# A change to a kernel

A Trainium2 kernel in raw Bass. Each change is traced through the code before it is run; then its result is given, and at the end why.

## The inputs

From the reference program:

~~~python
D_MODEL = 1024
BATCH = 1
SEQ = 1024
DEPTH = 1
DEC_BATCH = 8
DEC_SEQ = 1
PAST_LEN = 4096
PAGE_SIZE = 128
N_META = 16
SSD_HEADS = 8
SSD_HEAD_DIM = 64
SSD_WIDTH = SSD_HEADS * SSD_HEAD_DIM
SSD_GROUPS = 2
D_STATE = 64
CONV_W = 4
CONV_DIM = SSD_WIDTH + 2 * SSD_GROUPS * D_STATE
SSD_CHUNK = 128
MLA_HEADS = 8
QK_NOPE = 64
QK_ROPE = 32
QK_DIM = QK_NOPE + QK_ROPE
V_DIM = 64
MLA_WIDTH = MLA_HEADS * V_DIM
Q_LORA = 384
KV_LORA = 256
ROPE_THETA = 10000.0
Q_BLOCK = 128
ATTN_SCALE = QK_DIM ** -0.5
D_FF = -(-8 * D_MODEL // (3 * 256)) * 256
EPS = 1e-6
IN_COLS = SSD_WIDTH + CONV_DIM + SSD_HEADS + Q_LORA + KV_LORA + QK_ROPE
IN_SPLITS = (SSD_WIDTH, SSD_WIDTH + CONV_DIM, SSD_WIDTH + CONV_DIM + SSD_HEADS,
             SSD_WIDTH + CONV_DIM + SSD_HEADS + Q_LORA, IN_COLS - QK_ROPE)
kernel_name = 'hybrid_ssd_mla_meta_decoder_step'
~~~

The reference program's inputs, by name, type and shape:

~~~text
x_prompt: float32 [1, 1024, 1024]
x_sample: float32 [8, 1, 1024]
cache_kv_latent: float32 [1, 320, 128, 256]
cache_k_rope: float32 [1, 320, 128, 32]
state_conv: float32 [1, 8, 3, 768]
state_ssm: float32 [1, 8, 8, 64, 64]
page_table: int32 [8, 32]
meta_tokens: float32 [16, 1024]
attn_norm_g: float32 [1, 1024]
w_in: float32 [1, 1024, 1960]
conv_w: float32 [1, 4, 768]
conv_b: float32 [1, 768]
dt_bias: float32 [1, 8]
a_log: float32 [1, 8]
d_skip: float32 [1, 8]
ssd_norm_g: float32 [1, 512]
q_norm_g: float32 [1, 384]
w_uq: float32 [1, 384, 768]
kv_norm_g: float32 [1, 256]
w_ukv: float32 [1, 256, 1024]
q_head_g_nope: float32 [1, 64]
q_head_g_rope: float32 [1, 16]
k_head_g_nope: float32 [1, 64]
k_head_g_rope: float32 [1, 16]
mla_out_g: float32 [1, 512]
w_out: float32 [1, 1024, 1024]
ffn_norm_g: float32 [1, 1024]
w_gate: float32 [1, 1024, 2816]
w_up: float32 [1, 1024, 2816]
w_down: float32 [1, 2816, 1024]
~~~

## The kernel

This version passes the check below. Parts that the changes do not touch are left out, as marked.

~~~python
import math
from contextlib import ExitStack
import concourse.bass as bass
from concourse import mybir
F32 = mybir.dt.float32
F32R = mybir.dt.float32r
I32 = mybir.dt.int32
ALU = mybir.AluOpType
ACT = mybir.ActivationFunctionType
AXX = mybir.AxisListType.X
RMAX = bass.bass_isa.ReduceOp.max
ds = bass.ds
P = 128
D = 1024
KD = D // P
META = 16
SEQ = 1024
T = META + SEQ
NS = 8
TOK = T + NS
NT = SEQ // P
ODD = META + NS
SH, SP_, SN, SG = 8, 64, 64, 2
SW = SH * SP_
CONV = SW + 2 * SG * SN
CT = CONV // P
H, NOPE, ROPE, VD = 8, 64, 32, 64
# ... lines 28 to 39 left out
KM = (SW + H * VD) // P
# ... lines 41 to 46 left out
    def __init__(self, sem, name):
        self.sem, self.name, self.base, self.n, self.loop = sem, name, 0, 0, None
# ... lines 49 to 64 left out
def bc(ap, n, axis):
    shape = list(ap.shape)
    shape.insert(axis, n)
    return ap.unsqueeze(axis).to_broadcast(shape)
def by_head(ap, width):
    return ap.rearrange("p (h d) -> p h d", d=width)
def tiles_block(nc, a, s):
    ctx = ExitStack()
    sb = lambda name, shape: ctx.enter_context(nc.sbuf_tensor("t_" + name, shape, F32))
    sems = []
    def sem(name):
        sems.append(nc.alloc_semaphore("t_" + name))
        return sems[-1]
    ps = ctx.enter_context(nc.psum_tensor("t_ps", [P, 8, 512], F32))
# ... lines 79 to 90 left out
    ident = sb("ident", [P, P])
    upper = sb("upper", [P, P])
    ones = sb("ones", [P, P])
    mhalf = sb("mhalf", [P, 2 * H])
    eps = sb("eps", [P, 2 * H])
# ... lines 96 to 100 left out
    raw = [sb(f"raw{i}", [P, CT, 3 + P]) for i in range(2)]
# ... lines 102 to 147 left out
    weights = [sem(f"weights{i}") for i in range(KD)]
# ... lines 149 to 162 left out
    S = {n: sem(n) for n in names}
# ... lines 164 to 168 left out
    dve_steps = Steps(sem("dve_steps"), "dve")
    pool_steps = Steps(sem("pool_steps"), "pool")
    def out(ins, name):
        ins.then_inc(S[name], 1)
    def rows(t):
        return ODD if isinstance(t, int) and t == 0 else P
# ... lines 175 to 284 left out
    def _(pool):
        def rstd(dst, src):
            pool_steps(pool, pool.tensor_tensor(out=src, in0=src, in1=eps[0:src.shape[0], 0:src.shape[1]], op=ALU.add))
            return pool.tensor_tensor(out=dst, in0=src, in1=mhalf[0:src.shape[0], 0:src.shape[1]], op=ALU.pow)
# ... lines 289 to 293 left out
        pool_steps(pool, pool.affine_select(out=ident[:, :], in_=ident[:, :], compare_op=ALU.not_equal, fill=1.0,
                                            base=0, pattern=[[-1, P]], channel_multiplier=1))
# ... lines 296 to 322 left out
        def iteration(t, p, ahead):
            R = rows(t)
            C = META if R == ODD else P
# ... lines 326 to 375 left out
    def _(act):
# ... lines 377 to 433 left out
        def iteration(t, c, p, ahead, after_it):
            R = rows(t)
            C = META if R == ODD else P
# ... lines 437 to 473 left out
            up = ps[0:R, 6:8, :].rearrange("p b (h d) -> p b h d", d=NOPE + VD)
# ... lines 475 to 479 left out
            out(act.activation(junk_kr[0:R, :], kr[0:R, :], ACT.Square, scale=QK ** -0.5,
                               accum_out=stq[0:R, 4 * H:4 * H + 1]), "kr_squared")
# ... lines 482 to 486 left out
            for g in range(SG):
                w = SW // SG
                ins = act.activation(junk_y[0:C, g * w:(g + 1) * w], y[0:C, g * w:(g + 1) * w], ACT.Square,
                                     scale=w ** -0.5, accum_out=sty[0:C, g:g + 1])
# ... lines 491 to 511 left out
    def _(dve):
# ... lines 513 to 530 left out
        dve_steps(dve, dve.tensor_tensor(out=gqk[:, :], in0=gqk[:, :], in1=gk[:, :], op=ALU.mult))
# ... lines 532 to 534 left out
        def convolve(t, p):
            R = rows(t)
            odd = R == ODD
            C = META if odd else P
# ... lines 539 to 542 left out
            for kk in range(4):
                for j in range(CT):
                    parts = [(0, C, raw[p][:, j, kk:kk + C])]
                    if odd:
                        own = raw[p][:, j, 3 + META:3 + ODD] if kk == 3 else sT[:, j, 0:CW0].rearrange("p (b k) -> p b k", k=3)[:, :, kk]
# ... lines 548 to 560 left out
        def iteration(t, p, ahead, after_it):
            R = rows(t)
            odd = R == ODD
            C = META if odd else P
# ... lines 565 to 661 left out
    def _(pe):
# ... lines 663 to 700 left out
        def iteration(t, p, ahead, after_it):
            R = rows(t)
            C = META if R == ODD else P
# ... lines 704 to 808 left out
class Regions:
    def __init__(self, nc, ctx):
        arena = lambda name, size: Arena(nc, ctx, name, size)
        self.n_hi = arena("n_hi", KD * (SEQ + NS))
        self.n_lo = arena("n_lo", H * T)
        self.w_hi = arena("w_hi", KM * D)
        self.w_lo = arena("w_lo", H * T)
        self.rows = arena("rows", 2 * KD * P)
        sb = lambda name, shape: ctx.enter_context(nc.sbuf_tensor("r_" + name, shape, F32))
        self.mix_g, self.ffn_g, self.mhalf, self.eps = sb("mix_g", [P, KM]), sb("ffn_g", [P, KD]), sb("mhalf", [P, 2]), sb("eps", [P, 2])
        self.ident = self.w_lo.views(KM * D)("ident", [P, P])
class Arena:
    def __init__(self, nc, ctx, name, size):
        self.nc, self.size = nc, size
        ctx.enter_context(nc.sbuf_tensor("r_" + name, [P, size], F32))
        self.base = nc.sbuf_base - 4 * size
    def views(self, at=0):
        def view(name, shape, dt=F32):
            nonlocal at
            begin, at = at, at + (math.prod(shape[1:]) + 7) // 8 * 8
            assert at <= self.size, (name, at, self.size)
            return self.nc.alloc_sbuf_tensor_at(name, shape, dt, offset=self.base + 4 * begin)
        return view
class OutWeights:
    def __init__(self, nc, ctx, regions):
        sem = lambda name: ctx.enter_context(nc.semaphore("w_" + name))
        self.raw = regions.w_lo.views()("w_raw", [P, KM, D])
        self.hi, self.lo = regions.w_hi.views()("w_hi", [P, KM, D], F32R), regions.w_lo.views()("w_lo", [P, KM, D], F32R)
# ... lines 837 to 842 stand in the diff
    def load_rows(self, sp, s, i, t):
        R, row, att_row = (NS, T, SEQ) if t == 0 else (P, (t - 1) * P + META, (t - 1) * P)
        sp.dma_start(self.ys[i % 2][0:R, :], s["ys"][row:row + R, :]).then_inc(self.rows_loaded[i % 2], 16)
        sp.dma_start(self.at[i % 2][0:R, :], s["att"][att_row:att_row + R, :]).then_inc(self.rows_loaded[i % 2], 16)
    def high(self, act, k):
        act.activation(self.hi[:, k, :], self.raw[:, k, :], ACT.Copy).then_inc(self.hi_done, 1)
# ... lines 849 to 855 stand in the diff
        sem = lambda name: ctx.enter_context(nc.semaphore("p_" + name))
        self.a, self.s = a, s
        self.ids = sb("ids", [1, NS * NPG], I32)
        self.latn = [region.views()(f"p_latn{i}", [P, NPG, KL]) for i, region in enumerate((regions.w_hi, regions.n_hi))]
        self.krn = [sb(f"krn{i}", [P, NPG, ROPE]) for i in range(2)]
        self.wk = sb("wk", [P, 2, H * NOPE])
        self.qn = sb("qn", [NOPE, H, NS])
        self.qr = sb("qr", [P, H, NS])
        self.ids_loaded, self.w_loaded = sem("ids_loaded"), sem("w_loaded")
        self.lat_loaded = [[sem(f"lat_loaded{i}{g}") for g in range(NG)] for i in range(2)]
# ... lines 866 to 875 left out
    def load(self, sp, b, p):
        for pg in range(NPG):
            with sp.register(f"page{b}_{pg}") as reg:
                sp.reg_load(reg, self.ids[0:1, ds(b * NPG + pg, 1)])
                page = sp.snap(reg, min_val=0, max_val=self.a["cache_kv_latent"].shape[1] - 1)
                for dst, src in ((self.latn, "cache_kv_latent"), (self.krn, "cache_k_rope")):
                    sp.dma_start(dst[p][:, pg, :],
                                 self.a[src][0, ds(page, 1), :, :].rearrange("o t d -> (o t) d")).then_inc(
                                     self.lat_loaded[p][pg // GP], 16)
def attention_block(nc, s, pages, regions):
    ctx = ExitStack()
    sb = lambda name, shape, dt=F32: ctx.enter_context(nc.sbuf_tensor("a_" + name, shape, dt))
    sem = lambda name: ctx.enter_context(nc.semaphore("a_" + name))
    HT = 4
    QT = 32
# ... lines 891 to 896 left out
    K = len(units)
# ... lines 898 to 902 left out
    for t in range(NT):
        own = [n for n in range(K) if units[n][0] == t]
# ... lines 905 to 909 left out
    ps = ctx.enter_context(nc.psum_tensor("a_ps", [P, 8, 512], F32))
# ... lines 911 to 926 left out
    ident = sb("ident", [P, P])
    loaded = [sem(f"loaded{t}") for t in range(5)]
    load_of = [0, 1, 2, 3, 3] + [4] * (NT - 4)
    loads = [3 * 16 * load_of.count(i) for i in range(5)]
    consts, scores_ready, max_ready, exp_done = [
        sem(n) for n in ("consts", "scores_ready", "max_ready", "exp_done")]
    turned = [sem("turned_for_dve"), sem("turned_for_act")]
    copied = [sem("copied_by_dve"), sem("copied_by_act")]
    o_ready, att_done, att_stored = sem("o_ready"), sem("att_done"), sem("att_stored")
    oT_copied, back_ready = sem("oT_copied"), sem("back_ready")
    dve_steps = Steps(sem("dve_steps"), "attention dve")
    pool_steps = Steps(consts, "attention constants")
# ... lines 939 to 946 left out
    def places(n):
        t, heads = units[n]
        W = (t + 1) * P
# ... lines 950 to 965 left out
    def _(sp):
        for t in range(NT + 1):
            cols = slice(t * P, min(T, (t + 1) * P))
            n = cols.stop - cols.start
            sp.dma_start(k[:, :, cols], s["kT"][:, :, cols].rearrange("h d t -> d h t")).then_inc(loaded[load_of[t]], 16)
            sp.dma_start(q[:, :, cols], s["qT"][:, :, cols].rearrange("h d t -> d h t")).then_inc(loaded[load_of[t]], 16)
            sp.dma_start(v[0:n, t, :], s["v"][cols, :]).then_inc(loaded[load_of[t]], 16)
# ... lines 973 to 987 left out
    def _(pool):
        pool_steps(pool, pool.memset(ident[:, :], 0.0))
        pool_steps(pool, pool.affine_select(out=ident[:, :], in_=ident[:, :], compare_op=ALU.not_equal, fill=1.0,
                                            base=0, pattern=[[-1, P]], channel_multiplier=1))
        pool_steps(pool, pool.memset(mask[:, :], 0.0))
        pool_steps(pool, pool.affine_select(out=mask[:, :], in_=mask[:, :], compare_op=ALU.is_ge, fill=NEG,
                                            base=0, pattern=[[-1, P]], channel_multiplier=1))
        pool_steps(pool, pool.memset(tmask[:, :], 0.0))
        for j in range(HT):
            own = slice(j * QT, (j + 1) * QT)
# ... lines 998 to 1001 left out
    def _(dve):
        def maximum(n):
            m = mx[n % 4]
            dve.wait_ge(scores_ready, n + 1)
            if not is_tail(n):
# ... lines 1007 to 1012 left out
                own = src[:, :, W - P:W]
                dve_steps(dve, dve.tensor_tensor(out=own, in0=own, in1=bc(mask[:, :], nh, 1), op=ALU.add))
            else:
                nh = 1
                lo = 1536 * (n % 2)
                own = flat[:, lo + SEQ:lo + T]
# ... lines 1019 to 1029 left out
        def finish(j):
# ... lines 1031 to 1035 left out
            dve.tensor_tensor(out=by_head(att[:, t, cols], VD), in0=by_head(ps[:, BACK_BANK, 0:len(heads) * VD], VD),
                              in1=bc(l, VD, 2), op=ALU.mult).then_inc(att_done, 1)
        def finish_tail(n):
# ... lines 1039 to 1041 left out
            dve.wait_ge(o_ready, outputs_before(n) + 1)
# ... lines 1043 to 1056 left out
    def _(act):
        def exps(n):
# ... lines 1059 to 1065 left out
            else:
                u, lo = tails.index(n), 1536 * (n % 2)
                ins = act.activation(prob[n % 2][:, :], flat[:, lo:lo + T], ACT.Exp, bias=nmx[n % 4][:, 0:1], scale=SCALE,
                                     accum_out=ltail[:, u:u + 1])
            ins.then_inc(exp_done, 1)
        def copy_second(n):
            act.wait_ge(turned[1], n + 1)
            w = len(blocks_of(n)[1]) * P if not is_tail(n) else 4 * P
            act.activation(pt[1][pt_slot(n)][:, :, :].rearrange("p b r -> p (b r)")[:, 0:w], ps[:, 7, 0:w], ACT.Copy).then_inc(copied[1], 1)
        def keep_turned_output(j):
            w = len(heads_of(j)) // 2
            act.wait_ge(o_ready, outputs_before(jobs[j][-1]) + 1)
            if j >= 4:
                act.wait_ge(back_ready, j - 3)
            act.activation(oT[j % 4][:, 0:w, :], ps[:, O_BANK, 0:w * P].rearrange("p (w r) -> p w r", r=P),
                           ACT.Copy).then_inc(oT_copied, 1)
# ... lines 1082 to 1089 left out
    def _(pe):
        def scores(n):
            if n >= 2:
                pe.wait_ge(exp_done, n - 1)
            if not is_tail(n):
                t, heads = units[n]
                at, W = places(n)
                if n == first_unit[t]:
                    pe.wait_ge(loaded[load_of[t]], loads[load_of[t]])
# ... lines 1099 to 1103 left out
            else:
                u = tails.index(n)
                lo = 1536 * (n % 2)
                pe.wait_ge(loaded[load_of[NT]], loads[load_of[NT]])
# ... lines 1108 to 1191 left out
class Decode:
    def __init__(self, nc, ctx, a, s, ps, pages, regions):
        sem = lambda name: ctx.enter_context(nc.semaphore("s_" + name))
        tail = regions.n_lo.views()
        self.HP = HP = 32
        self.a, self.s, self.ps, self.latn, self.ident = a, s, ps, pages.latn, regions.ident
        self.prob = tail("s_b_prob", [P, NPG, HP])
        self.ssq = [tail(f"s_b_ssq{i}", [P, NPG, H]) for i in range(2)]
        self.sraw = [tail(f"s_b_sraw{i}", [P, NPG, H]) for i in range(2)]
        self.rs, self.krs = tail("s_b_rs", [P, NPG, H]), tail("s_b_krs", [P, NPG])
        self.scs = [tail(f"s_b_scs{i}", [P, P]) for i in range(2)]
        self.mxp, self.mx8, self.mxd = tail("s_b_mxp", [P, H]), tail("s_b_mx8", [H, 1]), tail("s_b_mxd", [H, H])
        self.lp, self.ol, self.oLT = tail("s_b_lp", [P, H]), tail("s_b_ol", [P, KL]), tail("s_b_oLT", [P, 2, H, NS])
        self.m_all, self.l_all = tail("s_b_m_all", [1, NS * H]), tail("s_b_l_all", [1, NS * H])
        self.ones8, self.ones, self.sel = tail("s_b_ones8", [H, P]), tail("s_b_ones", [P, 1]), tail("s_b_sel", [P, H])
        self.wv = tail("s_b_wv", [P, 2, H * VD])
        self.q1, self.k1 = tail("s_b_q1", [NS, H, QK]), tail("s_b_k1", [NS, H, QK])
        self.gq, self.gk = tail("s_b_gq", [NS, QK]), tail("s_b_gk", [NS, QK])
        self.v1, self.oup = tail("s_b_v1", [NS, H * VD]), tail("s_b_oup", [NS, H * VD])
        self.mg = tail("s_b_mg", [NS, 10, H])
        self.yn, self.zn = tail("s_b_yn", [NS, SW]), tail("s_b_zn", [NS, SW])
        self.new_loaded, self.ml_moved, self.stored = sem("new_loaded"), sem("ml_moved"), sem("stored")
        names = """consts wk_hi_done wk_lo_done h_done l_done sum_done ln_done wkT_ready wkT_copied qabs_ready qabs_copied qrope_copied qab_ready t_ready tc_ready
    tc_copied k_ready sq_done red_done sc_ready sc_copied scT_ready sraw_done krsq_done krs_done ssq_done rs_ready
    f2_done mxT_ready mxd_ready mxa_ready f3_done prob_ready lp_ready o_ready ol_copied oT_ready oT_copied up_ready
    merge_in merge_exp att_done
    dec_done xd_done u_done h1_done hc_done sy_done y_gated y_squared y_rstd y_normed m_saved""".split()
        self.S = {n: sem(n) for n in names}
        self.pool_steps, self.dve_steps = Steps(sem("pool_steps"), "samples pool"), Steps(sem("dve_steps"), "samples dve")
    def out(self, ins, name):
        ins.then_inc(self.S[name], 1)
# ... lines 1223 to 1244 left out
    def store(self, sp):
        sp.wait_ge(self.S["att_done"], 1)
        sp.dma_start(self.s["att"][SEQ:SEQ + NS, :], self.oup[:, :]).then_inc(self.stored, 16)
    def rstd(self, act, b, p):
        act.wait_ge(self.S["ssq_done"], b + 1)
        self.out(act.activation(self.rs[:, :, :], self.ssq[p][:, :, :], ACT.Ln), "ln_done")
        act.wait_ge(self.S["ln_done"], b + 1)
        self.out(act.activation(self.rs[:, :, :], self.rs[:, :, :], ACT.Exp, scale=-0.5), "rs_ready")
    def exponents(self, act, b, p):
        act.wait_ge(self.S["f3_done"], b + 1)
        act.wait_ge(self.S["o_ready"], b + 1)
        self.out(act.activation(self.prob[:, :, 0:H], self.sraw[p][:, :, :], ACT.Exp, scale=SCALE), "prob_ready")
    def save_ol(self, act, b):
        act.wait_ge(self.S["o_ready"], b + 2)
# ... lines 1259 to 1264 left out
        self.out(act.activation(pair, pair, ACT.Exp, scale=SCALE), "merge_exp")
# ... lines 1266 to 1270 left out
        S, ps, ssq, sraw, rs, steps = self.S, self.ps, self.ssq[p], self.sraw[p], self.rs, self.dve_steps
# ... lines 1272 to 1310 left out
    def merge(self, dve):
        S, steps, row = self.S, self.dve_steps, lambda i: self.mg[:, i, :]
# ... lines 1313 to 1323 left out
        dve.wait_ge(S["up_ready"], 1)
# ... lines 1325 to 1353 left out
    def up(self, pe):
# ... lines 1355 to 1361 left out
def samples_block(nc, a, s, pages, regions, weights, d):
    ctx = ExitStack()
    sb = lambda name, shape, dt=F32: ctx.enter_context(nc.sbuf_tensor("s_b_" + name, shape, dt))
    sem = lambda name: ctx.enter_context(nc.semaphore("s_" + name))
    HP = d.HP
    BH = NS * SH
    ps = d.ps
# ... lines 1369 to 1383 left out
    ident, mhalf, eps = regions.ident, regions.mhalf, regions.eps
# ... lines 1385 to 1393 left out
    S, pool_steps, dve_steps = d.S, d.pool_steps, d.dve_steps
# ... lines 1395 to 1401 left out
    def _(sp):
# ... lines 1403 to 1414 left out
        for m in range(1, NS // 2):
            for p in range(2):
                b = m * 2 + p
                sp.wait_ge(S["o_ready"], b)
                sp.wait_ge(ids_loaded, 16)
                pages.load(sp, b, p)
                if b == 2:
                    sp.wait_ge(S["sy_done"], 1)
                    sp.wait_ge(y_stored, 16)
                    for k in range(KM):
                        sp.dma_start(weights.raw[:, k, :], a["w_out"][0, k * P:(k + 1) * P, :]).then_inc(weights.loaded, 16)
                if b == 3:
# ... lines 1427 to 1429 left out
                    for k in range(KM):
                        src = a["ssd_norm_g"] if k < KM // 2 else a["mla_out_g"]
                        c = k % (KM // 2) * P
                        sp.dma_start(regions.mix_g[:, k:k + 1], src[0, c:c + P].unsqueeze(1)).then_inc(weights.gains_loaded, 16)
                    sp.dma_start(regions.ffn_g[:, :], a["ffn_norm_g"][0].rearrange("(k p) -> p k", p=P)).then_inc(weights.gains_loaded, 16)
# ... lines 1435 to 1440 left out
    def _(act):
# ... lines 1442 to 1447 left out
        for j in range(GP):
            own = slice(j * ROPE, (j + 1) * ROPE)
# ... lines 1450 to 1459 left out
        def slot(b, p, g, ahead, behind):
# ... lines 1461 to 1465 left out
            for j in range(GP):
# ... lines 1467 to 1471 left out
                if b == NS - 1 and (g, j) in HIGH_AFTER:
                    weights.high(act, HIGH_AFTER[g, j])
            act.wait_ge(S["sc_ready"], gg + 1)
            out(act.activation(scs[g % 2][:, :], ps[:, 5, 0:P], ACT.Copy), "sc_copied")
            if behind and g == 0:
# ... lines 1477 to 1483 stand in the diff
                    weights.high(act, 3 * (g - 5) + k)
        high_parts(0, 0)
# ... lines 1486 to 1494 left out
        for g in range(NG):
            slot(NS - 1, 1, g, g + 1 < NG, True)
            if g == 3:
                act.wait_ge(S["y_gated"], 1)
                for gr in range(SG):
                    w = SW // SG
                    ins = act.activation(yj[:, gr * w:(gr + 1) * w], yn[:, gr * w:(gr + 1) * w], ACT.Square,
                                         scale=w ** -0.5, accum_out=ysm[:, gr:gr + 1])
                out(ins, "y_squared")
    @block.gpsimd
    def _(pool):
# ... lines 1506 to 1512 left out
        pool.memset(d.ones[:, :], 1.0).then_inc(S["o_ready"], 1)
        pool.memset(mhalf[:, :], -0.5).then_inc(S["oT_ready"], 1)
        pool.memset(eps[:, :], EPS).then_inc(S["oT_copied"], 1)
# ... lines 1516 to 1530 left out
        def slot(b, p, g, ahead, behind):
            if ahead:
                whole(*following(b, g))
# ... lines 1534 to 1540 stand in the diff
            "wk_lo_done")
        whole(0, 0)
# ... lines 1543 to 1575 left out
    def _(dve):
# ... lines 1577 to 1594 left out
        def slot(b, p, g, ahead, behind):
# ... lines 1596 to 1601 left out
            for j in range(GP):
                dve.wait_ge(S["sq_done"], gg * GP + j + 1)
                out(dve.tensor_reduce(ssq[p][:, GP * g + j, :], by_head(ksq[j % 2][:, :], NOPE), AXX, ALU.add), "red_done")
            if g > 0:
                d.keep_scores(dve, b, p, g - 1)
            if behind and g in (1, 2, 3, 4):
# ... lines 1608 to 1615 stand in the diff
                take_query(b + 1, 1 - p)
        dve.wait_ge(S["qabs_ready"], 1)
# ... lines 1618 to 1656 left out
    def _(pe):
# ... lines 1658 to 1731 left out
                for g in range(NG):
                    slot(b, p, g, True, True)
# ... lines 1734 to 1743 stand in the diff
    ps = d.ps
    AW = H * VD
    LAST = NT
    mix_g, ffn_g, mhalf, eps, ident = regions.mix_g, regions.ffn_g, regions.mhalf, regions.eps, regions.ident
# ... lines 1748 to 1755 stand in the diff
    st_at = [sb(f"st_at{i}", [P, 2]) for i in range(2)]
    x_loaded = [sem(f"x_loaded{i}") for i in range(2)]
    names = """at_squared at_rstd at_normed ysT_ready atT_ready mv0_ready mv1_ready mix_hi_done mix_lo_done
    o_ready h_done h_squared h_rstd n_ready nTa_ready nTb_ready nTa_copied nTb_copied""".split()
    S = {x: sem(x) for x in names}
    pool_steps, dve_steps = Steps(sem("pool_steps"), "mixing pool"), Steps(sem("dve_steps"), "mixing dve")
    block = ctx.enter_context(nc.Block())
    def out(ins, name):
        ins.then_inc(S[name], 1)
# ... lines 1765 to 1769 left out
    def rows(i):
        return NS if i == LAST else P
    def rows_loaded(eng, i):
        eng.wait_ge(weights.rows_loaded[i % 2], (i // 2 + 1) * 32)
    @block.sync
    def _(sp):
        sp.dma_start(h[:, 1, :], a["x_prompt"][0, 0:P, :]).then_inc(x_loaded[0], 16)
        sp.dma_start(h[:, 2:NT + 1, :], a["x_prompt"][0, P:SEQ, :].rearrange("(t p) d -> p t d", p=P)).then_inc(x_loaded[1], 16)
        sp.dma_start(h[0:NS, 0, :], a["x_sample"].rearrange("b s d -> (b s) d")).then_inc(x_loaded[1], 16)
        for i in range(2, NT + 1):
# ... lines 1780 to 1783 left out
            if i == LAST:
                sp.wait_ge(d.stored, 32)
# ... lines 1786 to 1792 stand in the diff
            pool_steps(pool, pool.tensor_tensor(out=buf[0:R, 0:1], in0=buf[0:R, 0:1], in1=eps[0:R, 0:1], op=ALU.add))
            return pool.tensor_tensor(out=buf[0:R, 1:2], in0=buf[0:R, 0:1], in1=mhalf[0:R, 0:1], op=ALU.pow)
# ... lines 1795 to 1797 left out
        def low_parts(i):
            R = rows(i)
            for j in range(2):
                pool.wait_ge(S["mix_hi_done"], i * 2 + j + 1)
                out(pool.tensor_tensor(out=mix_lo[i % 2][:, 4 * j:4 * j + 4, 0:R], in0=mv[j][:, :, 0:R],
# ... lines 1803 to 1808 stand in the diff
            if i < LAST:
# ... lines 1810 to 1817 stand in the diff
            R = rows(i)
            after(act, "at_squared", i)
            rows_loaded(act, i)
            after(act, "at_rstd", i - 1)
            out(act.activation(junk[0:R, :], at[i % 2][0:R, :], ACT.Square, scale=AW ** -0.5,
                               accum_out=st_at[i % 2][0:R, 0:1]), "at_squared")
        def high_parts(i):
            R = rows(i)
            for j in range(2):
                act.wait_ge(S[f"mv{j}_ready"], i + 1)
                out(act.activation(mix_hi[i % 2][:, 4 * j:4 * j + 4, 0:R], mv[j][:, :, 0:R], ACT.Copy), "mix_hi_done")
# ... lines 1829 to 1834 stand in the diff
            if i == 1:
                d.save_ol(act, NS - 1)
            if i < LAST:
                high_parts(i + 1)
            if i < LAST - 1:
                att_square(i + 2)
            if i == 0:
# ... lines 1842 to 1847 stand in the diff
                               accum_out=st[i % 2][0:R, 0:1]), "h_squared")
    @block.vector
    def _(dve):
# ... lines 1851 to 1861 left out
        def residual(i):
            R = rows(i)
            if i < 2:
                dve.wait_ge(x_loaded[i], 16 + 16 * i)
            dve.wait_ge(S["o_ready"], i + 1)
            rows_ = h[0:R, tile(i), :].rearrange("p (c n) -> p c n", c=2)
            out(dve.tensor_tensor(out=rows_, in0=ps[0:R, 2 + 2 * (i % 2):4 + 2 * (i % 2), :], in1=rows_, op=ALU.add), "h_done")
        def normed(i):
            R = rows(i)
# ... lines 1871 to 1877 stand in the diff
                                      in1=bc(ffn_g[:, 4 * j:4 * j + 4], R, 2), op=ALU.mult), name + "_copied")
            dve.wait_ge(S["nTb_copied"], i + 1)
            for j in range(2):
                ins = dve.tensor_scalar(nT_hi[:, 4 * j:4 * j + 4, col:col + R], nv[j][:, :, 0:R], 1.0, None, ALU.mult)
            dve_steps(dve, ins)
            for j in range(2):
                ins = dve.tensor_tensor(out=nT_lo[:, 4 * j:4 * j + 4, col:col + R], in0=nv[j][:, :, 0:R],
                                        in1=nT_hi[:, 4 * j:4 * j + 4, col:col + R].bitcast(F32), op=ALU.subtract)
            if i == 0:
                dve_steps(dve, ins)
        d.keep_scores(dve, NS - 1, 1, NG - 1)
        d.finish(dve, NS - 1, 1, 0)
        dve.wait_ge(weights.gains_loaded, 16 * (KM + 1))
# ... lines 1891 to 1896 stand in the diff
        d.finish(dve, NS - 1, 1, 2)
        weights.low(dve, 7)
# ... lines 1899 to 1911 left out
        for i in range(2, NT + 1):
# ... lines 1913 to 1915 left out
            if i < LAST:
                for j in range(2):
                    keep_mix(i + 1, j)
# ... lines 1919 to 1927 stand in the diff
            R = rows(i)
            rows_loaded(pe, i)
# ... lines 1930 to 1940 left out
        def turn_norms(i):
            R = rows(i)
            pe.wait_ge(S["n_ready"], i + 1)
            for j, name in enumerate(("nTa", "nTb")):
                after(pe, name + "_copied", i)
                for k in range(4):
                    ins = pe.transpose(ps[:, 6 + j, k * P:k * P + R], n[i % 2][0:R, (4 * j + k) * P:(4 * j + k + 1) * P],
                                       ident[0:R, 0:R])
                out(ins, name + "_ready")
# ... lines 1950 to 1968 left out
        def project(i):
            R = rows(i)
            after(pe, "h_done", i - 1)
            for k in range(KM):
                between(i, k)
# ... lines 1974 to 1980 stand in the diff
                        ins = pe.matmul(ps[0:R, 2 + 2 * (i % 2) + c, :], m[i % 2][:, k, 0:R], w[:, k, cols],
                                        start=(k == 0 and w is weights.hi and m is mix_hi),
                                        stop=(k == KM - 1 and m is mix_lo))
            out(ins, "o_ready")
        d.scores_back(pe, NS - 1, NG - 1)
        turn_ssd(0)
# ... lines 1987 to 1995 stand in the diff
    KF = FF // P
    PARTS = KF // 2
    COLS = SEQ + NS
# ... lines 1999 to 2021 stand in the diff
    block = ctx.enter_context(nc.Block())
    def out(ins, name):
        ins.then_inc(S[name], 1)
    def known(t):
        return isinstance(t, int)
# ... lines 2027 to 2034 left out
                steps.end((end - 1) // 2)
    @block.sync
# ... lines 2037 to 2045 stand in the diff
                sp.wait_ge(S["wd_lo_done"], i)
                sp.wait_ge(S["down_ready"], (i - 1) * TILES + 1)
            sp.dma_start(wd_raw[:, :, :], a["w_down"][0, ds(row, 2 * P), :].rearrange("(j p) d -> p j d", p=P)).then_inc(wd_loaded, 16)
# ... lines 2049 to 2061 left out
        sp.wait_ge(y_stored, 16 * TILES)
    @block.gpsimd
# ... lines 2064 to 2072 stand in the diff
                if not (known(f) and f == KF - 1):
                    low_up(f + 1, 1 - fi)
                if fi == 1:
                    pool.wait_ge(S["wd_hi_done"], i + 1)
                    out(pool.tensor_tensor(out=wd_lo[:, :, :], in0=wd_raw[:, :, :], in1=wd_hi[:, :, :].bitcast(F32),
                                           op=ALU.subtract), "wd_lo_done")
                for c in range(NC):
                    cols = slice(c * W, (c + 1) * W)
                    pool.wait_ge(S["hid_hi_done"], f * NC + c + 1)
                    out(pool.tensor_tensor(out=hid_lo[q][:, fi, cols], in0=e[c][:, :], in1=hid_hi[q][:, fi, cols].bitcast(F32),
# ... lines 2083 to 2089 stand in the diff
        for j in range(4):
            pool_steps(pool, pool.affine_select(out=sum_s[:, j % 2, :], in_=sum_s[:, j % 2, :], compare_op=ALU.not_equal,
# ... lines 2092 to 2097 left out
    def _(act):
        def high_up(f, p):
            act.wait_ge(gu_loaded, (f + 1) * 32)
# ... lines 2101 to 2107 stand in the diff
                if not (known(f) and f == KF - 1):
                    high_up(f + 1, 1 - fi)
                for c in range(NC):
                    cols = slice(c * W, (c + 1) * W)
                    act.wait_ge(S["gate_ready"], f * NC + c + 1)
                    if not (known(f) and f == 0):
                        act.wait_ge(S["hid_lo_done"], f * NC + c - 2)
# ... lines 2115 to 2117 left out
                    if fi == 1 and c == 0:
                        act.wait_ge(wd_loaded, (i + 1) * 16)
                        if not (known(i) and i == 0):
                            act.wait_ge(S["down_ready"], i * TILES)
# ... lines 2122 to 2128 stand in the diff
    @block.vector
    def _(dve):
        def add_down(i, q):
            for t in range(TILES):
# ... lines 2133 to 2139 left out
                if known(i) and i == PARTS - 1 and t == 3:
                    dve.wait_ge(S["sample_ready"], 1)
                    rows_ = h[0:NS, 0, :].rearrange("p (c n) -> p c n", c=2)
                    out(dve.tensor_tensor(out=rows_, in0=ps[0:NS, 0:2, :], in1=rows_, op=ALU.add), "sample_done")
                rows_ = h[0:R, t, :].rearrange("p (c n) -> p c n", c=2)
                bank = 4 + 2 * ((q + t) % 2)
                out(dve.tensor_tensor(out=rows_, in0=ps[0:R, bank:bank + 2, :], in1=rows_, op=ALU.add), "h_added")
        def part(i, q):
            for fi in range(2):
# ... lines 2149 to 2151 left out
                for c in range(NC):
                    bank = 2 * ((fi + c) % 2)
                    dve.wait_ge(S["exp_done"], f * NC + c + 1)
# ... lines 2155 to 2157 left out
                    dve.wait_ge(S["up_ready"], f * NC + c + 1)
                    out(dve.tensor_tensor(out=e[c][:, :], in0=ps[:, bank + 1, 0:W], in1=e[c][:, :], op=ALU.mult), "v_ready")
                    if c == NC - 1:
# ... lines 2161 to 2166 stand in the diff
    def _(pe):
        def hidden(f, fi):
            for c in range(NC):
                cols = slice(c * W, (c + 1) * W)
# ... lines 2171 to 2179 stand in the diff
                                            start=(k == 0 and w is gu_hi and x is nT_hi), stop=(k == KD - 1 and w is gu_lo))
                    out(ins, name)
        def down(i, q):
# ... lines 2183 to 2191 left out
            pe.wait_ge(S["wd_lo_done"], i + 1)
            pe.wait_ge(S["hid_lo_done"], (i + 1) * 2 * NC)
            for t in range(1, TILES):
                R, col = P, (t - 1) * P
# ... lines 2196 to 2216 left out
def program(nc, a):
# ... lines 2218 to 2223 left out
    with nc.allow_non_contiguous_dma(reason="small vectors into columns"):
        tiles_block(nc, a, s)
        with ExitStack() as kept, ExitStack() as both:
            regions = Regions(nc, kept)
            weights = OutWeights(nc, kept, regions)
# ... lines 2229 to 2245 stand in the diff
    ("k_rope_prompt", (1, 1, T, ROPE)), ("conv_prompt", (1, 1, 3, CONV)), ("ssm_prompt", (1, 1, SH, SP_, SN)),
    ("kv_latent_sample", (1, NS, 1, KL)), ("k_rope_sample", (1, NS, 1, ROPE)), ("conv_sample", (1, NS, 3, CONV)),
# ... lines 2248 to 2272 left out
~~~

## The check

Each version is built for the chip and then run in the instruction-level simulator with its race detector on. The run must end, and the outputs must be finite and agree with the reference within bounds. A version can fail by a data race, a semaphore race, a deadlock, NaN or inf, wrong values, a read of memory that it has not written, or a refusal by the build. The simulator fills memory that was never written with NaN and refuses most reads of bytes that still belong to an earlier tile.

## Change 1, to the kernel above

~~~diff
--- before.py
+++ after.py
@@ -837,6 +837,7 @@
         rows = regions.rows.views()
         self.ys = [rows(f"m_ys{i}", [P, SW]) for i in range(2)]
         self.at = [rows(f"m_at{i}", [P, H * VD]) for i in range(2)]
+        self.lo_by_pool, self.lo_by_dve = (0, 1, 2, 4, 6), (3, 5, 7)
         self.loaded, self.hi_done, self.gains_loaded = sem("loaded"), sem("hi_done"), sem("gains_loaded")
         self.lo_done = [sem(f"lo_done{i}") for i in range(2)]
         self.rows_loaded = [sem(f"rows_loaded{i}") for i in range(2)]
@@ -849,7 +850,10 @@
     def low(self, eng, k):
         eng.wait_ge(self.hi_done, k + 1)
         eng.tensor_tensor(out=self.lo[:, k, :], in0=self.raw[:, k, :], in1=self.hi[:, k, :].bitcast(F32),
-                          op=ALU.subtract).then_inc(self.lo_done[k % 2], 1)
+                          op=ALU.subtract).then_inc(self.lo_done[k in self.lo_by_dve], 1)
+    def wait_low(self, pe, k):
+        own = self.lo_by_dve if k in self.lo_by_dve else self.lo_by_pool
+        pe.wait_ge(self.lo_done[k in self.lo_by_dve], own.index(k) + 1)
 class Pages:
     def __init__(self, nc, ctx, a, s, regions):
         sb = lambda name, shape, dt=F32: ctx.enter_context(nc.sbuf_tensor("p_" + name, shape, dt))
@@ -1477,7 +1481,7 @@
                 d.rstd(act, b - 1, 1 - p)
             if behind and g == 5:
                 d.save_ol(act, b - 1)
-            if b == NS - 1 and g >= 5:
+            if b == NS - 1 and g in (5, 6):
                 if g == 5:
                     act.wait_ge(weights.loaded, 16 * KM)
                 for k in range(2):
@@ -1534,7 +1538,7 @@
             if g == (NG - 4 if b == NS - 1 else NG - 2):
                 rope_squares(b, p)
             if b == NS - 1 and g in (6, 7):
-                for k in (0,) if g == 6 else (2, 4):
+                for k in (0,) if g == 6 else (1, 2):
                     weights.low(pool, k)
         pool.wait_ge(S["wk_hi_done"], 1)
         out(pool.tensor_tensor(out=wk_lo[:, :, :], in0=wk[:, :, :], in1=wk_hi[:, :, :].bitcast(F32), op=ALU.subtract),
@@ -1608,8 +1612,6 @@
                 d.finish(dve, b - 1, 1 - p, g)
             if g == (NG - 2 if b == NS - 1 else NG - 1):
                 rope_sums(b)
-            if b == NS - 1 and g >= 6:
-                weights.low(dve, 1 if g == 6 else 3)
             if b == NS - 2 and g >= 5:
                 d.new_scores(dve, g - 5)
             if g == 6 and not (isinstance(b, int) and b == NS - 1):
@@ -1734,10 +1736,27 @@
         for g in range(NG):
             slot(NS - 1, 1, g, g + 1 < NG, True)
     ctx.close()
-def load_gate_up(sp, a, gu_raw, gu_loaded, col):
-    for j, w in enumerate(("w_gate", "w_up")):
-        sp.dma_start(gu_raw[:, j, :, :], a[w][0, :, ds(col, P)].rearrange("(k p) c -> p k c", p=P)).then_inc(gu_loaded, 16)
-def mixing_block(nc, a, s, h, nT_hi, nT_lo, gu_raw, gu_loaded, regions, weights, d):
+class UpWeights:
+    def __init__(self, nc, ctx, regions):
+        sem = lambda name: ctx.enter_context(nc.semaphore("u_" + name))
+        self.halves = Arena(nc, ctx, "halves", 4 * KM * P)
+        at_first, at_second = self.halves.views(), regions.w_hi.views()
+        self.raw = regions.rows.views()("gu_raw", [P, 2, KD, P])
+        self.hi, self.lo = [], []
+        for i, view in enumerate((at_first, at_second)):
+            self.hi.append(view(f"f_gu_hi{i}", [P, 2, KD, P], F32R))
+            self.lo.append(view(f"f_gu_lo{i}", [P, 2, KD, P], F32R))
+        self.loaded, self.hi_done, self.lo_done = sem("loaded"), sem("hi_done"), sem("lo_done")
+    def load(self, sp, a, col):
+        for j, w in enumerate(("w_gate", "w_up")):
+            sp.dma_start(self.raw[:, j, :, :], a[w][0, :, ds(col, P)].rearrange("(k p) c -> p k c", p=P)).then_inc(self.loaded, 16)
+    def high(self, act, f, p, j):
+        act.activation(self.hi[p][:, j, :, :], self.raw[:, j, :, :], ACT.Copy).then_inc(self.hi_done, 1)
+    def low(self, pool, f, p, j):
+        pool.wait_ge(self.hi_done, f * 2 + j + 1)
+        pool.tensor_tensor(out=self.lo[p][:, j, :, :], in0=self.raw[:, j, :, :], in1=self.hi[p][:, j, :, :].bitcast(F32),
+                           op=ALU.subtract).then_inc(self.lo_done, 1)
+def mixing_block(nc, a, s, h, nT_hi, nT_lo, up, regions, weights, d):
     ctx = ExitStack()
     sb = lambda name, shape, dt=F32: ctx.enter_context(nc.sbuf_tensor("m_" + name, shape, dt))
     sem = lambda name: ctx.enter_context(nc.semaphore("m_" + name))
@@ -1748,8 +1767,9 @@
     ys, at = weights.ys, weights.at
     junk = sb("junk", [P, AW])
     mv = [sb(f"mv{i}", [P, KM // 2, P]) for i in range(2)]
-    mix_hi = [sb(f"mix_hi{i}", [P, KM, P], F32R) for i in range(2)]
-    mix_lo = [sb(f"mix_lo{i}", [P, KM, P], F32R) for i in range(2)]
+    at_halves = up.halves.views()
+    mix_hi = [at_halves(f"m_mix_hi{i}", [P, KM, P], F32R) for i in (1, 0)][::-1]
+    mix_lo = [at_halves(f"m_mix_lo{i}", [P, KM, P], F32R) for i in (1, 0)][::-1]
     n = [sb(f"n{i}", [P, D]) for i in range(2)]
     nv = [sb(f"nv{i}", [P, KD // 2, P]) for i in range(2)]
     st = [sb(f"st{i}", [P, 2]) for i in range(2)]
@@ -1786,7 +1806,7 @@
             sp.wait_ge(S["atT_ready"], i - 1)
             weights.load_rows(sp, s, i, tile(i))
         sp.wait_ge(S["atT_ready"], NT + 1)
-        load_gate_up(sp, a, gu_raw, gu_loaded, 0)
+        up.load(sp, a, 0)
     @block.gpsimd
     def _(pool):
         def rstd(buf, R):
@@ -1803,6 +1823,7 @@
                                        in1=mix_hi[i % 2][:, 4 * j:4 * j + 4, 0:R].bitcast(F32), op=ALU.subtract), "mix_lo_done")
         att_rstd(0)
         low_parts(0)
+        weights.low(pool, 4)
         att_rstd(1)
         weights.low(pool, 6)
         for i in range(NT + 1):
@@ -1810,8 +1831,10 @@
                 low_parts(i + 1)
             if i < LAST - 1:
                 att_rstd(i + 2)
-            pool.wait_ge(S["h_squared"], i + 1)
-            out(rstd(st[i % 2], rows(i)), "h_rstd")
+            if i < LAST:
+                pool.wait_ge(S["h_squared"], i + 1)
+                out(rstd(st[i % 2], rows(i)), "h_rstd")
+        up.low(pool, 0, 0, 0)
     @block.scalar
     def _(act):
         def att_square(i):
@@ -1829,6 +1852,8 @@
         att_square(0)
         d.rstd(act, NS - 1, 1)
         high_parts(0)
+        weights.high(act, 6)
+        weights.high(act, 7)
         att_square(1)
         for i in range(NT + 1):
             R = rows(i)
@@ -1842,6 +1867,11 @@
                 d.exponents(act, NS - 1, 1)
             if i == 1:
                 d.merge_exponents(act)
+            if i == LAST:
+                act.wait_ge(up.loaded, 32)
+                act.wait_ge(S["o_ready"], LAST)
+                up.high(act, 0, 0, 0)
+                continue
             after(act, "nTb_ready", i - 1)
             act.wait_ge(S["h_done"], i + 1)
             out(act.activation(n[i % 2][0:R, :], h[0:R, tile(i), :], ACT.Square, scale=D ** -0.5,
@@ -1871,7 +1901,7 @@
             dve.wait_ge(S["h_rstd"], i + 1)
             out(dve.tensor_scalar(n[i % 2][0:R, :], h[0:R, tile(i), :], st[i % 2][0:R, 1:2], None, ALU.mult), "n_ready")
         def keep_norms(i):
-            R, col = (NS, SEQ) if i == LAST else (P, i * P)
+            R, col = P, i * P
             for j, name in enumerate(("nTa", "nTb")):
                 dve.wait_ge(S[name + "_ready"], i + 1)
                 out(dve.tensor_tensor(out=nv[j][:, :, 0:R], in0=ps[:, 6 + j, :].rearrange("p (k r) -> p k r", k=4)[:, :, 0:R],
@@ -1891,6 +1921,7 @@
         keep_mix(0, 0)
         scale_att(0)
         keep_mix(0, 1)
+        weights.low(dve, 3)
         d.finish(dve, NS - 1, 1, 1)
         weights.low(dve, 5)
         scale_att(1)
@@ -1919,9 +1950,8 @@
             if i == 2:
                 keep_norms(0)
             keep_norms(i - 1)
-            residual(i)
-        normed(LAST)
-        keep_norms(LAST)
+            if i < LAST:
+                residual(i)
     @block.tensor
     def _(pe):
         def turn_ssd(i):
@@ -1974,7 +2004,7 @@
                 if k % 4 == 0:
                     pe.wait_ge(S["mix_lo_done"], i * 2 + k // 4 + 1)
                 if i == 0:
-                    pe.wait_ge(weights.lo_done[k % 2], k // 2 + 1)
+                    weights.wait_low(pe, k)
                 for c in range(2):
                     cols = slice(c * 512, (c + 1) * 512)
                     for m, w in ((mix_hi, weights.hi), (mix_hi, weights.lo), (mix_lo, weights.hi)):
@@ -1987,9 +2017,8 @@
         turn_att(0)
         for i in range(NT + 1):
             project(i)
-        turn_norms(LAST)
     ctx.close()
-def ffn_block(nc, a, h, nT_hi, nT_lo, gu_raw, gu_loaded, regions):
+def ffn_block(nc, a, ps, h, nT_hi, nT_lo, up, regions):
     ctx = ExitStack()
     sb = lambda name, shape, dt=F32: ctx.enter_context(nc.sbuf_tensor("f_" + name, shape, dt))
     sem = lambda name: ctx.enter_context(nc.semaphore("f_" + name))
@@ -1999,23 +2028,23 @@
     NC = 3
     W = COLS // NC
     TILES = NT + 1
-    ps = ctx.enter_context(nc.psum_tensor("f_ps", [P, 8, 512], F32))
     start = sb("start", [P, 2])
-    up_parts, hid_parts = regions.w_hi.views(), regions.w_lo.views()
-    gu_hi = [up_parts(f"f_gu_hi{i}", [P, 2, KD, P], F32R) for i in range(2)]
-    gu_lo = [up_parts(f"f_gu_lo{i}", [P, 2, KD, P], F32R) for i in range(2)]
+    down_parts, hid_parts = regions.w_hi.views(4 * KD * P), regions.w_lo.views()
+    gu_hi, gu_lo, gu_loaded = up.hi, up.lo, up.loaded
     wd_raw = sb("wd_raw", [P, 2, D])
-    wd_hi = sb("wd_hi", [P, 2, D], F32R)
-    wd_lo = sb("wd_lo", [P, 2, D], F32R)
+    wd_hi, wd_lo = down_parts("f_wd_hi", [P, 2, D], F32R), down_parts("f_wd_lo", [P, 2, D], F32R)
     e = [sb(f"e{i}", [P, W]) for i in range(NC)]
     hid_hi = [hid_parts(f"f_hid_hi{i}", [P, 2, COLS], F32R) for i in range(2)]
     hid_lo = [hid_parts(f"f_hid_lo{i}", [P, 2, COLS], F32R) for i in range(2)]
     CG = 32
+    at_last = regions.w_lo.views(3 * 2 * COLS)
+    n_s, nv_s = at_last("f_n_s", [NS, D]), at_last("f_nv_s", [P, KD, NS])
+    st_s = sb("st_s", [NS, 2])
     hid_s = [sb(f"hid_s{i}", [P, 2, CG]) for i in range(2)]
     acc_s = sb("acc_s", [P, 512])
     sum_s = sb("sum_s", [P, 2, NS])
     wd_loaded, y_stored = sem("wd_loaded"), sem("y_stored")
-    names = """gu_hi_done gu_lo_done wd_hi_done wd_lo_done gate_ready up_ready exp_done v_ready hid_hi_done hid_lo_done
+    names = """h_s_done s_squared s_rstd s_normed s_turned s_kept nT_s_done wd_hi_done wd_lo_done gate_ready up_ready exp_done v_ready hid_hi_done hid_lo_done
     down_ready h_added consts hid_s_done sample_ready sample_done""".split()
     S = {x: sem(x) for x in names}
     dve_steps, pool_steps = Steps(sem("dve_steps"), "ffn dve"), Steps(sem("pool_steps"), "ffn pool")
@@ -2037,9 +2066,9 @@
     def _(sp):
         def load_up(f):
             col = f * P if known(f) else sp.snap(f * P)
-            sp.wait_ge(S["gu_lo_done"], f * 2)
+            sp.wait_ge(up.lo_done, f * 2)
             sp.wait_ge(wd_loaded, 16)
-            load_gate_up(sp, a, gu_raw, gu_loaded, col)
+            up.load(sp, a, col)
         def load_down(i):
             row = i * 2 * P if known(i) else sp.snap(i * 2 * P)
             if not (known(i) and i == 0):
@@ -2064,9 +2093,7 @@
     def _(pool):
         def low_up(f, p):
             for j in range(2):
-                pool.wait_ge(S["gu_hi_done"], f * 2 + j + 1)
-                out(pool.tensor_tensor(out=gu_lo[p][:, j, :, :], in0=gu_raw[:, j, :, :],
-                                       in1=gu_hi[p][:, j, :, :].bitcast(F32), op=ALU.subtract), "gu_lo_done")
+                up.low(pool, f, p, j)
         def part(i, q):
             for fi in range(2):
                 f = i * 2 + fi
@@ -2083,7 +2110,10 @@
                                            op=ALU.subtract), "hid_lo_done")
         pool.memset(start[:, 0:1], 0.0).then_inc(S["h_added"], 1)
         pool.memset(start[:, 1:2], 0.0).then_inc(S["h_added"], 1)
-        low_up(0, 0)
+        up.low(pool, 0, 0, 1)
+        pool.wait_ge(S["s_squared"], 1)
+        pool_steps(pool, pool.tensor_tensor(out=st_s[:, 0:1], in0=st_s[:, 0:1], in1=regions.eps[0:NS, 0:1], op=ALU.add))
+        out(pool.tensor_tensor(out=st_s[:, 1:2], in0=st_s[:, 0:1], in1=regions.mhalf[0:NS, 0:1], op=ALU.pow), "s_rstd")
         for i in range(2):
             pool.memset(hid_s[i][:, :, :], 0.0)
         pool_steps(pool, pool.memset(sum_s[:, :, :], 0.0))
@@ -2101,7 +2131,7 @@
             if not (known(f) and f < 2):
                 act.wait_ge(S["up_ready"], (f - 1) * NC)
             for j in range(2):
-                out(act.activation(gu_hi[p][:, j, :, :], gu_raw[:, j, :, :], ACT.Copy), "gu_hi_done")
+                up.high(act, f, p, j)
         def part(i, q):
             for fi in range(2):
                 f = i * 2 + fi
@@ -2122,7 +2152,9 @@
                         out(act.activation(wd_hi[:, :, :], wd_raw[:, :, :], ACT.Copy), "wd_hi_done")
                     act.wait_ge(S["v_ready"], f * NC + c + 1)
                     out(act.activation(hid_hi[q][:, fi, cols], e[c][:, :], ACT.Copy), "hid_hi_done")
-        high_up(0, 0)
+        up.high(act, 0, 0, 1)
+        act.wait_ge(S["h_s_done"], 1)
+        out(act.activation(n_s[:, :], h[0:NS, 0, :], ACT.Square, scale=D ** -0.5, accum_out=st_s[:, 0:1]), "s_squared")
         parts_in_loop(act, part, PARTS - 2)
         part(PARTS - 2, 1)
         part(PARTS - 1, 0)
@@ -2161,6 +2193,17 @@
                         dve.wait_ge(S["consts"], 1)
                         dve.wait_ge(S["v_ready"], f * NC + c + 1)
                         out(dve.tensor_scalar(hid_s[q][:, fi, 0:NS], e[c][:, W - NS:W], 1.0, None, ALU.mult), "hid_s_done")
+        rows_ = h[0:NS, 0, :].rearrange("p (c n) -> p c n", c=2)
+        out(dve.tensor_tensor(out=rows_, in0=ps[0:NS, 2:4, :], in1=rows_, op=ALU.add), "h_s_done")
+        dve.wait_ge(S["s_rstd"], 1)
+        out(dve.tensor_scalar(n_s[:, :], h[0:NS, 0, :], st_s[:, 1:2], None, ALU.mult), "s_normed")
+        dve.wait_ge(S["s_turned"], 1)
+        out(dve.tensor_tensor(out=nv_s[:, :, :], in0=ps[:, 6, 0:KD * NS].rearrange("p (k r) -> p k r", k=KD),
+                              in1=bc(regions.ffn_g[:, :], NS, 2), op=ALU.mult), "s_kept")
+        dve.wait_ge(S["s_kept"], 1)
+        dve_steps(dve, dve.tensor_scalar(nT_hi[:, :, SEQ:SEQ + NS], nv_s[:, :, :], 1.0, None, ALU.mult))
+        out(dve.tensor_tensor(out=nT_lo[:, :, SEQ:SEQ + NS], in0=nv_s[:, :, :], in1=nT_hi[:, :, SEQ:SEQ + NS].bitcast(F32),
+                              op=ALU.subtract), "nT_s_done")
         parts_in_loop(dve, part, PARTS, dve_steps, 4 * 3 * NC)
         add_down(PARTS - 1, 0)
     @block.tensor
@@ -2171,9 +2214,16 @@
                 bank = 2 * ((fi + c) % 2)
                 if not (known(f) and f * NC + c < 2):
                     pe.wait_ge(S["v_ready"], f * NC + c - 1)
+                if known(f) and f == 0 and c == 1:
+                    pe.wait_ge(S["s_normed"], 1)
+                    for k in range(KD):
+                        ins = pe.transpose(ps[:, 6, k * NS:(k + 1) * NS], n_s[:, k * P:(k + 1) * P], regions.ident[0:NS, 0:NS])
+                    out(ins, "s_turned")
+                if known(f) and f == 0 and c == NC - 1:
+                    pe.wait_ge(S["nT_s_done"], 1)
                 for j, name in enumerate(("gate_ready", "up_ready")):
                     if c == 0:
-                        pe.wait_ge(S["gu_lo_done"], f * 2 + j + 1)
+                        pe.wait_ge(up.lo_done, f * 2 + j + 1)
                     for k in range(KD):
                         for w, x in ((gu_hi, nT_hi), (gu_hi, nT_lo), (gu_lo, nT_hi)):
                             ins = pe.matmul(ps[:, bank + j, 0:W], w[fi][:, j, k, :], x[:, k, cols],
@@ -2229,17 +2279,16 @@
             with ExitStack() as early:
                 pages = Pages(nc, early, a, s, regions)
                 attention_block(nc, s, pages, regions)
-                ps = both.enter_context(nc.psum_tensor("sm_ps", [P, 8, 512], F32))
+                ps = kept.enter_context(nc.psum_tensor("sm_ps", [P, 8, 512], F32))
                 d = Decode(nc, both, a, s, ps, pages, regions)
                 samples_block(nc, a, s, pages, regions, weights, d)
+            up = UpWeights(nc, kept, regions)
             h = kept.enter_context(nc.sbuf_tensor("h", [P, NT + 1, D], F32))
-            gu_loaded = kept.enter_context(nc.semaphore("gu_loaded"))
             nT_hi, nT_lo = (region.views()(name, [P, KD, SEQ + NS], F32R)
                             for name, region in (("nT_hi", regions.n_hi), ("nT_lo", regions.n_lo)))
-            gu_raw = regions.rows.views()("gu_raw", [P, 2, KD, P])
-            mixing_block(nc, a, s, h, nT_hi, nT_lo, gu_raw, gu_loaded, regions, weights, d)
+            mixing_block(nc, a, s, h, nT_hi, nT_lo, up, regions, weights, d)
             both.close()
-            ffn_block(nc, a, h, nT_hi, nT_lo, gu_raw, gu_loaded, regions)
+            ffn_block(nc, a, ps, h, nT_hi, nT_lo, up, regions)
     return s
 _OUTS = [
     ("y_prompt", (1, SEQ, D)), ("y_sample", (NS, 1, D)), ("kv_latent_prompt", (1, 1, T, KL)),
~~~

### Trace

1. Hunks in order.
   - `OutWeights`: splits `lo_done` into pool ks (0,1,2,4,6) and dve ks (3,5,7), and adds `wait_low`.
   - Samples block: act does its pairs of `high` at g 5 and 6 only, pool does `low` 0 then 1, 2, and dve does none.
   - `UpWeights`: new arena `halves` (4096 floats), `gu_raw` on `rows`, second pair on `w_hi`, semaphores `loaded`, `hi_done`, `lo_done`.
   - Mixing: `mix_hi` and `mix_lo` move into `halves`. `up.load`, `up.high(…0,0,0)` and `up.low(…0,0,0)` are added, the sample tile's residual and norm are removed, and `weights.low` 4, 3 and `weights.high` 6, 7 are added.
   - FFN: takes `ps`, puts `wd_hi/lo` in `w_hi`, and adds the sample tile's residual, norm and transposes (banks 2, 3, 6; seven new semaphores).
   - `program`: `ps` and `up` are owned by `kept`.

2. Are the `high` numbers still issued in order, as `wait_ge(self.hi_done, k + 1)` assumes? At g=5, `3 * (g - 5) + k` gives 0, 1; at g=6 it gives 3, 4. The old g=7 gave 6, 7, so `HIGH_AFTER` supplies 2 and 5; its table is left out. Act now issues 6, 7 in mixing after `high_parts(0)`, still last. Pool's `low` 1, 2 at g=7 need `hi_done` 2 and 3, where the old code needed 5 for k=4 at the same place. Nothing tighter appears.

3. Does each `lo_done` count identify its piece? Pool issues 0, then 1, 2, then 4 after `low_parts(0)`, then 6 after `att_rstd(1)`. `own.index(k) + 1` gives 1, 2, 3, 4, 5. Dve issues 3, 5, 7, giving 1, 2, 3. Each semaphore has one incrementing engine, and the orders match the tuples. `lo` overlays `raw` at offset 0, and each low waits for the high that read it.

4. Can the moved pieces form a cycle? Act's `high_parts(0)` waits on `mv0_ready`, `mv1_ready`, which come from `keep_mix(0, 0)` and `keep_mix(0, 1)`; dve issues both before `low(dve, 3)`. Then `high` 6, 7 have no wait of their own. Pool `low` 4 needs 5 highs, already done in samples; pool `low` 6 and dve `low` 7 need act's new pair. Act's pair does not depend on either, and PE's `project(0)` comes after. No cycle.

5. Layout of `halves`, in floats. `mix_hi[1]` is 0–1024, `mix_hi[0]` 1024–2048, `mix_lo[1]` 2048–3072, `mix_lo[0]` 3072–4096; `[::-1]` restores the list index. `gu_hi[0]` is 0–2048, `gu_lo[0]` 2048–4096. With j=0, `up.high` writes 0–1024 and `up.low` 2048–3072, exactly the odd buffers. The last tile is 8, even. Tile 7 is their last user, and `act.wait_ge(S["o_ready"], LAST)` waits for 8, which `project(7)` supplies. PE had waited for `mix_lo_done`, so pool's reads of `mix_hi[1]` are finished too. Pool then waits for `up.hi_done` 1.

6. Is `gu_raw` filled over live rows? It covers all 2048 floats of `rows`, and `sp.wait_ge(S["atT_ready"], NT + 1)` precedes `up.load`. The two DMAs give 32, the full count act waits for. The Trainium skill's DMA page says only the full count means landed; that is what is used. In the FFN the j=1 high and low bring both counts to 2, and `load_up(1)` waits for `up.lo_done` 2.

7. Do the removed sample-tile steps leave a waiter short? Act's `continue` leaves 8 `h_squared`; pool's guarded loop gives 8 `h_rstd`. Normalising tile 7 needs 8. For its banks `project(8)` needs residual 6 only, since two bank pairs alternate. `keep_norms(7)` came before `residual(8)` in the old dve order, so PE's transposes of tile 7 cannot depend on the removed residual. The call inside `between` is left out.

8. The sample residual in FFN. Tile 8 projects to `2 + 2 * (8 % 2)`, banks 2 and 3; dve reads `ps[0:NS, 2:4, :]`, and `ps` is the same tensor kept open. Does PE overwrite it first? Hidden c=0 uses banks 0, 1; c=1 uses 2, 3, but waits first for `s_normed`, issued after `h_s_done`. `h[0:NS, 0, :]` was loaded under `x_loaded[1]` 32, awaited in `residual(1)`.

9. The chain: dve `h_s_done` → act `s_squared` → pool add, pow, `s_rstd` → dve `s_normed` → PE `s_turned` → dve `s_kept` → `nT_s_done`. PE does c=0 first, needing only `up.lo_done` 1 and 2; pool issues j=1 before waiting for `s_squared`. At c=2 PE waits for `v_ready` 1, which dve reaches after a prelude whose last PE need is `s_turned`, issued at c=1. It is acyclic. Columns 688–1032 are the first to hold 1024–1032, and c=2 waits for `nT_s_done`.

10. Bytes under `n_s`, `nv_s`, `ident`. `at_last` starts at 6192: `n_s` to 7216, `nv_s` to 7280. `hid_lo[1]` is 6192–8256 and also reaches `ident` at 8192. It is first written for i=1 (f=2), after PE passed f=0, c=2 behind `nT_s_done`, itself behind `s_turned`. Transposes and reads are over. Act's junk write to `n_s` is ordered before dve's by `s_rstd`.

11. Bank 6 receives eight fp32 transposes of 8 columns. The Trainium skill's PSUM page says `first_mm` clears bits, not data, so earlier columns survive. `down` reuses bank 6 only after hidden f=1, past the dve read. Operands are legal: pool touches SBUF only, and dve has at most one PSUM input in each add or multiply.

12. `w_hi`: second pair 0–4096, `wd_hi` 4096–6144, `wd_lo` 6144–8192, exactly its size. In the mixing block the printed SBUF sum is arenas 140544 + small vectors 80 + `halves` 16384 + `h` 36864 + `junk`, `mv`, `n`, `nv` 18432 + stats 32 = 212336 against about 212,800. `halves` replaces 16384 of mix buffers, so the total is unchanged. The FFN loses 16384 of `wd` and gains 16384. Keeping `ps` while dropping `f_ps` avoids two whole-PSUM tensors.

13. One more `dve_steps` call now precedes the dve loop. `Steps` carries `base`, `n` and `loop`, but its body and `parts_in_loop` are left out; pool's steps already precede loops. Nothing printed contradicts a nonzero start.

14. No fault follows from the printed lines. The riskiest access is act's write of `gu_hi[0]` over `mix_hi[1]` during the last projection; it is closed by `act.wait_ge(S["o_ready"], LAST)` and the reversed placement. A pass is the forecast, with the unseen step counter as the residual doubt.

Verdict before the run: it passes the check (chance of passing: 86 in 100).

### Result

The version passed the check.

## Why change 1 passed

A near version read memory that it had not written, or went out of bounds:

~~~text
RuntimeError: Attempt to read data for psum tensor f_ps (id: 4) accessed memory that's potentially conflicting with
  - sm_ps (line 2283, 
~~~

From that version to this one:

~~~diff
--- before.py
+++ after.py
@@ -2019,5 +2019,5 @@
             project(i)
     ctx.close()
-def ffn_block(nc, a, h, nT_hi, nT_lo, up, regions):
+def ffn_block(nc, a, ps, h, nT_hi, nT_lo, up, regions):
     ctx = ExitStack()
     sb = lambda name, shape, dt=F32: ctx.enter_context(nc.sbuf_tensor("f_" + name, shape, dt))
@@ -2029,5 +2029,4 @@
     W = COLS // NC
     TILES = NT + 1
-    ps = ctx.enter_context(nc.psum_tensor("f_ps", [P, 8, 512], F32))
     start = sb("start", [P, 2])
     down_parts, hid_parts = regions.w_hi.views(4 * KD * P), regions.w_lo.views()
@@ -2281,5 +2280,5 @@
                 pages = Pages(nc, early, a, s, regions)
                 attention_block(nc, s, pages, regions)
-                ps = both.enter_context(nc.psum_tensor("sm_ps", [P, 8, 512], F32))
+                ps = kept.enter_context(nc.psum_tensor("sm_ps", [P, 8, 512], F32))
                 d = Decode(nc, both, a, s, ps, pages, regions)
                 samples_block(nc, a, s, pages, regions, weights, d)
@@ -2290,5 +2289,5 @@
             mixing_block(nc, a, s, h, nT_hi, nT_lo, up, regions, weights, d)
             both.close()
-            ffn_block(nc, a, h, nT_hi, nT_lo, up, regions)
+            ffn_block(nc, a, ps, h, nT_hi, nT_lo, up, regions)
     return s
 _OUTS = [
~~~

The easiest break was the sample tile's residual crossing a block. `project(8)` in the mixing block writes banks 2 and 3 (`2 + 2 * (8 % 2)`), but its add now stands in the FFN block: `in0=ps[0:NS, 2:4, :]`. The bytes must still belong to the tensor under whose name they are read.

`ps = kept.enter_context(nc.psum_tensor("sm_ps", ...))` holds that tensor past `both.close()`, and `ffn_block(nc, a, ps, ...)` passes it on. In the near version `sm_ps` was entered in `both` and closed, and `ffn_block` opened `f_ps`. Its run stopped at a read of `f_ps` "potentially conflicting with" `sm_ps`. The message does not name the instruction; likely it is this add, the first printed FFN read of PSUM data made by the mixing block. The deciding rule comes from the check's text and the message: most reads, under a new tensor, of bytes that still belong to an earlier one are refused.

Overwriting is closed too. Hidden c=0 uses banks 0 and 1; before c=1 uses 2 and 3, PE waits for `s_normed`, which dve issues after `h_s_done`.

The other overlay also holds. With order `(1, 0)`, `mix_hi[1]` and `mix_lo[1]` lie at floats 0–1024 and 2048–3072, which the early `up.high` and `up.low` overwrite while tile 8 uses the even buffers. `act.wait_ge(S["o_ready"], LAST)` waits for `project(7)`.

The trace in hindsight. Step 8 decided it, with its words "`ps` is the same tensor kept open"; step 12 adds the dropped `f_ps`, though neither spells out that a read under a new name would be refused. Steps 5 and 10 close two more of the new overlays, and step 9 the wait chain.



Recounted: 212336 bytes in mixing, `n_s` and `nv_s` at floats 6192 to 7280, sample columns 1024 to 1032 inside c=2's 688 to 1032.

Steps 2 and 4 rested on the left-out `HIGH_AFTER`, step 7 on `after` and `between`, step 11 on the `down` body, step 13 on `Steps` and `parts_in_loop`. The result settles these doubts for this build in the simulator; a chip run is not run.

To carry over. When a consumer of PSUM moves into a later block, check that the producer's tensor stays open and is read under its own name, and that no matmul reuses its banks before the read.
